# A change to a kernel

A Trainium2 kernel in Tile for eight cores. Each change is traced through the code before it is run; then its result is given, and at the end why.

## The inputs

From the reference program:

~~~python
D_MODEL = 1024
BATCH = 1
SEQ = 512
DEPTH = 2
CHUNK = 64
N_MIXERS = 2
N_MLSTM = (DEPTH + 1) // 2
N_RGLRU = DEPTH // 2
ML_HEADS = 8
ML_QK_DIM = D_MODEL // 2 // ML_HEADS
ML_V_DIM = D_MODEL // ML_HEADS
ML_QK = ML_HEADS * ML_QK_DIM
ML_V = ML_HEADS * ML_V_DIM
ML_IN = 2 * ML_QK + 2 * ML_V + 2 * ML_HEADS
GATE_CAP = 15.0
ML_M_INIT = -1e30
LRU_WIDTH = D_MODEL
LRU_BLOCKS = 4
LRU_BLOCK = LRU_WIDTH // LRU_BLOCKS
CONV_WIDTH = 4
LRU_C = 8.0
_FF_RAW = -(-8 * D_MODEL // 3)
D_FF = -(-_FF_RAW // 256) * 256
EPS = 1e-6
kernel_name = "hybrid_mlstm_rglru_trunk"
~~~

The reference program's inputs, by name, type and shape, before any split over the cores:

~~~text
x: bfloat16 [1, 512, 1024]
ml_w_in: bfloat16 [1, 1024, 3088]
ml_b_if: bfloat16 [1, 16]
ml_head_norm: bfloat16 [1, 1024]
ml_w_out: bfloat16 [1, 1024, 1024]
lru_w_in: bfloat16 [1, 1024, 2048]
lru_conv_w: bfloat16 [1, 4, 1024]
lru_conv_b: bfloat16 [1, 1024]
lru_w_gate_a: bfloat16 [1, 4, 256, 256]
lru_b_gate_a: bfloat16 [1, 1024]
lru_w_gate_x: bfloat16 [1, 4, 256, 256]
lru_b_gate_x: bfloat16 [1, 1024]
lru_lambda: bfloat16 [1, 1024]
lru_w_out: bfloat16 [1, 1024, 1024]
norm_pre_mix: bfloat16 [2, 1024]
norm_post_mix: bfloat16 [2, 1024]
norm_pre_ffn: bfloat16 [2, 1024]
norm_post_ffn: bfloat16 [2, 1024]
ffn_w_gate: bfloat16 [2, 1024, 2816]
ffn_w_up: bfloat16 [2, 1024, 2816]
ffn_w_down: bfloat16 [2, 2816, 1024]
~~~

## The kernel

This version passes the check below. Parts that the changes do not touch are left out, as marked.

~~~python
import math
from types import SimpleNamespace
import numpy as np
import concourse.bass as bass
from concourse import mybir
BF = mybir.dt.bfloat16
F32 = mybir.dt.float32
I32 = mybir.dt.int32
ALU = mybir.AluOpType
ACTF = mybir.ActivationFunctionType
AX8 = ("core_a", "core_b", "hbm")
G8 = [list(range(8))]
S, D, NB, EPS = 512, 1024, 4, 1e-6
EPS_MAIN = 1.0669231414794922e-05
EPS_REST = EPS * D / 32 - 3 * EPS_MAIN
NCH = 4
T = S // NCH
OT = T // 8
BPC = T // 128
KT = D // 128
DFF = 352
MT = [(0, 128), (128, 128), (256, 96)]
QKVO = 386
def input_shard_spec():
# ... lines 25 to 36 left out
    }
def kernel(tc, ins, outs):
    nc = tc.nc
    with (
        tc.sbuf_pool(name="const", bufs=1) as cp,
        tc.sbuf_pool(name="work", bufs=2) as wp,
        tc.psum_pool(name="ps", bufs=7) as pp,
        tc.psum_pool(name="warm", bufs=1) as warm,
    ):
        Kernel(tc, nc, ins, outs, cp, wp, pp, warm).run()
class Tile:
    def __init__(self, pool, shape, dt, name, tag, bufs, ready=0.0):
        self.pool, self.shape, self.dt, self.name, self.tag, self.bufs = pool, list(shape), dt, name, tag, bufs
        self.ready, self.real, self.log, self.psum = ready, None, [], tag == "ps"
        self.ids = np.arange(int(np.prod(shape[1:]))).reshape(shape[1:])
    def alloc(self):
        if self.real is None:
            if self.tag == "ps":
                self.real = self.pool.tile(self.shape, self.dt, name="ps", tag="ps")
            else:
                self.real = self.pool.tile(self.shape, self.dt, name=self.name, tag=self.tag, bufs=self.bufs)
        return self.real
    def __getitem__(self, idx):
        rest = idx[1:] if isinstance(idx, tuple) else ()
        mask = np.zeros(self.ids.size, bool)
        mask[np.atleast_1d(self.ids[rest]).ravel()] = True
        return View(self, [("__getitem__", (idx,), {})], mask)
class View:
    def __init__(self, tile, steps, mask):
        self.tile, self.steps, self.mask = tile, steps, mask
    def _more(self, name, *a, **k):
        return View(self.tile, self.steps + [(name, a, k)], self.mask)
    def __getitem__(self, idx):
        return self._more("__getitem__", idx)
    def rearrange(self, *a, **k):
        return self._more("rearrange", *a, **k)
    def unsqueeze(self, *a):
        return self._more("unsqueeze", *a)
    def to_broadcast(self, *a):
        return self._more("to_broadcast", *a)
    def bitcast(self, *a):
        return self._more("bitcast", *a)
    def real(self):
        v = self.tile.alloc()
        for n, a, k in self.steps:
            v = getattr(v, n)(*a, **k)
        return v
    @property
    def n(self):
        return int(self.mask.sum())
class Op:
    def __init__(self, eng, fn, reads, writes, dur, lat, table, key):
        self.eng, self.fn, self.dur, self.lat, self.table, self.key = eng, fn, dur, lat, table, key
        self.reads, self.writes, self.preds, self.succs = reads, writes, [], []
        self.start = self.end = None
LOAD = 1.3
WQK, WV, WO, MLO = 6.4, 8.2, 9.7, 10.8
TANH = {(0, 3), (1, 0)}
COLD = 3.5
RATE = 1750
BIAS = {
    "front": (12.0, 8.0, 4.0, 0.0),
    "ffn0": (12.0, 8.0, 4.0, 0.0),
    "lru": (12.0, 8.0, 4.0, 0.0),
    "ffn1": (12.0, 8.0, 4.0, 0.0),
    "final": (12.0, 8.0, 4.0, 0.0),
}
NLE, EXPT, SQRT, SILU = "natural_log_exp_and_others", "exp_and_others", "sqrt_and_others", "silu_and_others"
class Schedule:
    def __init__(self):
        self.ops, self.key, self.group, self.after = [], ("front", 0), None, None
        self.group_last = {}
    def add(self, eng, fn, reads, writes, dur, lat, table=None, pre=0.0):
        op = Op(eng, fn, reads, writes, dur, lat, table, self.key)
        preds = {}
        for views, is_w in ((reads, False), (writes, True)):
            for v in views:
                for other, mask, w in v.tile.log:
                    bank = v.tile.psum and "PE" in (eng, other.eng)
                    turn = v.tile.psum and other.eng != eng
                    if (w or is_w or turn) and other is not op and (bank or turn or (mask & v.mask).any()):
                        raw = w and not is_w
                        lag = other.lat if raw else (0.0 if other.eng == eng else other.lat)
                        preds[other] = max(preds.get(other, 0.0), lag + pre)
        if eng == "PE" and self.group is not None:
            before = self.group_last.get(self.group)
            if before is not None:
                preds.setdefault(before, 0.0)
            self.group_last[self.group] = op
        if self.after is not None:
            preds.setdefault(self.after, 0.0)
        op.preds = list(preds.items())
        for o, lag in op.preds:
            o.succs.append((op, lag))
        for views, is_w in ((reads, False), (writes, True)):
            for v in views:
                v.tile.log.append((op, v.mask, is_w))
        self.ops.append(op)
        return op
# ... lines 136 to 149 left out
        ready = {}
        done = []
        table = NLE
# ... lines 153 to 213 left out
class Engine:
    def __init__(self, sched, name, real):
        self._s, self._name, self._real = sched, name, real
    def __getattr__(self, method):
        def call(*args, **kw):
# ... lines 219 to 226 left out
            dur, lat = cost(self._name, method, writes, reads)
            def fn():
                r = lambda a: a.real() if isinstance(a, View) else a
                return getattr(self._real, method)(*[r(a) for a in args], **{k: r(a) for k, a in kw.items()})
            return self._s.add(self._name, fn, reads, writes, dur, lat, table)
        return call
def cost(eng, method, writes, reads):
    n = writes[0].n
    every = reads + writes
# ... lines 236 to 241 left out
    if eng == "DVE":
# ... lines 243 to 247 left out
        return (0.125 if psum else 0.06) + n * per, 0.13
    if eng == "ACT":
        return 0.13 + n / 1190.0, 0.1
    return 0.12 + n / 480.0, 0.1
class Kernel:
    def __init__(self, tc, nc, ins, outs, cp, wp, pp, warm):
        self.tc, self.hw, self.ins, self.out = tc, nc, ins, outs[0]
        self.cp, self.wp, self.pp = cp, wp, pp
        self.sched = Schedule()
        self.warm = warm.tile([128, 512], F32, name="warm")
        self.nc = SimpleNamespace(
            tensor=Engine(self.sched, "PE", nc.tensor),
            vector=Engine(self.sched, "DVE", nc.vector),
            scalar=Engine(self.sched, "ACT", nc.scalar),
            gpsimd=Engine(self.sched, "POOL", nc.gpsimd),
        )
    def ps(self, shape, dt=F32):
        return Tile(self.pp, shape, dt, "ps", "ps", 7)
    def c(self, shape, dt, name):
        return Tile(self.cp, shape, dt, name, name, 1)
    def w(self, shape, dt, name, bufs=2):
        return Tile(self.wp, shape, dt, name, name, bufs)
    def loaded(self, shape, dt, name, ready):
        t = Tile(self.cp, shape, dt, name, name, 1, ready)
        t.alloc()
        return t
    def load(self):
        nc, ins = self.hw, self.ins
        sp, act = nc.sync, nc.scalar
        def get(eng, tile, key, src):
            eng.dma_start(out=tile.real[key], in_=src)
        x = ins["x"]
        w = ins["ml_w_in"][0].rearrange("(k p) n -> p k n", p=128)
        self.xow = {0: self.loaded([OT, D], BF, "xow0", 3.2), 1: self.loaded([(NCH - 1) * OT, D], BF, "xow1", 4.6)}
        self.g0r = self.loaded([9, 128], BF, "g0r", 2.65)
        self.wqk = self.loaded([128, KT, 128], BF, "wqk", WQK)
        self.wv = self.loaded([128, KT, 130], BF, "wv", WV)
        self.wo = self.loaded([128, KT, 128], BF, "wo", WO)
        self.bif = self.loaded([1, 2], BF, "bif", 5.0)
        self.mlo = self.loaded([128, D], BF, "mlo", MLO)
        A = slice(None)
        bi = ins["ml_b_if"]
        get(act, self.g0r, (slice(0, 8), A), ins["norm_pre_mix"][0].rearrange("(k p) -> k p", p=128))
        get(act, self.g0r, (slice(8, 9), A), ins["ml_head_norm"][0:1, :])
        act.preload_act_table_set(NLE)
        pid = sp.partition_id()
        get(sp, self.xow[0], (A, A), x[0, bass.ds(sp.snap(pid * OT), OT), :])
        apid = act.partition_id()
        for c in range(1, NCH):
            e, p = (sp, pid) if c == 1 else (act, apid)
            get(e, self.xow[1], (slice((c - 1) * OT, c * OT), A), x[0, bass.ds(e.snap(p * OT) + c * T, OT), :])
        get(sp, self.wv, (A, A, slice(128, 129)), w[:, :, bass.ds(pid + 3072, 1)])
        get(sp, self.wv, (A, A, slice(129, 130)), w[:, :, bass.ds(pid + 3080, 1)])
        h128 = sp.snap(pid * 128)
        get(sp, self.wv, (A, A, slice(0, 128)), w[:, :, bass.ds(h128 + 1024, 128)])
        h64 = act.snap(apid * 64)
        get(act, self.wqk, (A, A, slice(0, 64)), w[:, :, bass.ds(h64, 64)])
        get(act, self.wqk, (A, A, slice(64, 128)), w[:, :, bass.ds(h64 + 512, 64)])
        get(sp, self.bif, (A, slice(0, 1)), bi[0:1, bass.ds(pid, 1)])
        get(sp, self.bif, (A, slice(1, 2)), bi[0:1, bass.ds(pid + 8, 1)])
        get(sp, self.wo, (A, A, A), w[:, :, bass.ds(h128 + 2048, 128)])
        get(sp, self.mlo, (A, A), ins["ml_w_out"][0])
        vr = self.vrows = self.loaded([128, 128], BF, "vrows", 15.5)
        nc.gpsimd.memset(vr.real[:], 0.0)
        def row(i, n, src):
            get(sp, vr, (slice(i, i + n), A), src)
        names = ["norm_pre_mix", "norm_post_mix", "norm_pre_ffn", "norm_post_ffn"]
        for i, nm in enumerate(names):
            row(16 * i, 16, ins[nm].rearrange("l (k p) -> (l k) p", p=128))
        cw = ins["lru_conv_w"][0]
        sib = sp.snap((pid // 2) * 256 + (128 - (pid % 2) * 128))
        row(64, 4, cw[:, bass.ds(h128, 128)])
        row(68, 4, cw[:, bass.ds(sib, 128)])
        row(72, 1, ins["lru_conv_b"][:, bass.ds(h128, 128)])
        row(73, 1, ins["lru_conv_b"][:, bass.ds(sib, 128)])
        row(74, 1, ins["lru_b_gate_a"][:, :])
        row(75, 1, ins["lru_b_gate_x"][:, :])
        row(76, 1, ins["lru_lambda"][:, :])
        self.fg, self.fu, self.fd = [None] * 2, [None] * 2, [None] * 2
        def load_ffn(l, ready):
            for nm, lst in (("gate", self.fg), ("up", self.fu)):
                t = lst[l] = self.loaded([128, KT, DFF], BF, f"f{nm}{l}", ready + (2.2 if nm == "up" else 0.0))
                get(sp, t, (A, A, A), ins[f"ffn_w_{nm}"][l].rearrange("(k p) n -> p k n", p=128))
            t = self.fd[l] = self.loaded([128, 3, D], BF, f"fd{l}", ready + 4.4)
            for m, (o, n) in enumerate(MT):
                get(sp, t, (slice(0, n), m, A), ins["ffn_w_down"][l, o:o + n, :])
        load_ffn(0, 19.8)
        self.pid, self.h128, self.sib = pid, h128, sib
        self.half = sp.snap((pid % 2) * 128)
        self.other = sp.snap(128 - (pid % 2) * 128)
        self.later_weights()
    def later(self, shape, name):
        return Tile(self.cp, shape, BF, name, name, 1)
    def later_weights(self):
        ins, h128 = self.ins, self.h128
        lw = ins["lru_w_in"][0].rearrange("(k p) n -> p k n", p=128)
        self.lwi = [self.later([128, KT, 128], f"lwi{i}") for i in range(3)]
        self.lg = [self.later([128, 2, 128], f"lg{i}") for i in range(2)]
        self.lwo = self.later([128, D], "lwo")
        p = self.pieces = [
            [(t[:], lw[:, :, bass.ds(o, 128)])] for t, o in zip(self.lwi, (h128 + 1024, self.sib + 1024, h128))
        ]
        small = []
        for t, nm in zip(self.lg, ("lru_w_gate_a", "lru_w_gate_x")):
            small += [(t[:, i, :], ins[nm][0, 0][bass.ds(o, 128), :]) for i, o in enumerate((self.half, self.other))]
        p.append(small)
        p.append([(self.lwo[:], ins["lru_w_out"][0])])
        for lst, nm in ((self.fg, "gate"), (self.fu, "up")):
            t = lst[1] = self.later([128, KT, DFF], f"f{nm}1")
            src = ins[f"ffn_w_{nm}"][1].rearrange("(k p) n -> p k n", p=128)
            p += [[(t[:, k:k + 2, :], src[:, k:k + 2, :])] for k in range(0, KT, 2)]
        t = self.fd[1] = self.later([128, 3, D], "fd1")
        p += [[(t[0:n, m, :], ins["ffn_w_down"][1, o:o + n, :])] for m, (o, n) in enumerate(MT)]
    def trickle(self):
        if not self.pieces:
            return
        gate = next(op for op in reversed(self.sched.ops) if op.eng == "CC")
        for view, src in self.pieces.pop(0):
            def fn(view=view, src=src):
                dma = self.hw.sync.dma_start(out=view.real(), in_=src)
                self.tc.add_manual_dep(
                    dma.ins, gate.inst.ins.name,
                    mybir.DependencyInfo(mybir.DependencyClass.Sync, mybir.DependencyReason.DATA),
                    reason="weights between the exchanges",
                )
            self.sched.after = gate
            self.sched.add("SP", fn, [], [view], max(view.n * 256 / 180e3, 0.3), 2.0)
            self.sched.after = None
    def consts(self):
        nc = self.nc
        gp, V = nc.gpsimd, nc.vector
        wz = self.c([128, 512], BF, "wz")
        V.memset(wz[:], 0.0)
        ones = self.c([128, 128], F32, "ones")
        V.memset(ones[:], 1.0)
        self.ones = ones
        self.rmean = self.c([128, 128], BF, "rmean")
        V.memset(self.rmean[:], 1.0 / D)
        self.onesb = self.c([1, 128], BF, "onesb")
        V.memset(self.onesb[:], 1.0)
        self.epsr = self.c([128, 3 * OT], BF, "epsr")
        V.memset(self.epsr[0:96, :], EPS_MAIN)
        V.memset(self.epsr[96:128, :], EPS_REST)
        idf = self.c([128, 128], F32, "idf")
        gp.affine_select(out=idf[:], in_=ones[:], pattern=[[-1, 128]], compare_op=ALU.is_equal,
                         fill=0.0, base=0, channel_multiplier=1)
        self.idf = idf
        self.idb = self.c([128, 128], BF, "idb")
        V.tensor_copy(self.idb[:], idf[:])
        self.um = self.c([128, 128], F32, "um")
        gp.affine_select(out=self.um[:], in_=ones[:], pattern=[[1, 128]], compare_op=ALU.is_ge,
                         fill=0.0, base=0, channel_multiplier=-1)
        self.mask = self.c([128, 128], F32, "mask")
        gp.memset(self.mask[:], 0.0)
        gp.affine_select(out=self.mask[:], in_=self.mask[:], pattern=[[1, 128]], compare_op=ALU.is_ge,
                         fill=1e30, base=0, channel_multiplier=-1)
        self.floor = self.c([128, 1], F32, "floor")
        gp.memset(self.floor[:], -1e30)
        self.p80 = self.c([128, 1], F32, "p80")
        gp.memset(self.p80[:], 80.0)
        self.m15 = self.c([128, 1], F32, "m15")
        gp.memset(self.m15[:], -15.0)
        self.mhalf = self.c([128, 1], F32, "mhalf")
        gp.memset(self.mhalf[:], -0.5)
        self.va = []
        for b in range(NB):
            va = self.c([128, 129], BF, f"va{b}")
            gp.memset(va[:, 128:129], 1.0)
            self.va.append(va)
        self.wz = wz
    def rsqrt(self, x, shp, name, times_x=None):
        V = self.nc.vector
        y0 = self.w(shp, F32, name + "_y", 3)
        V.tensor_scalar(out=y0[:].bitcast(I32), in0=x.bitcast(I32), scalar1=-0.5, scalar2=float(0x5F3759DF),
                        op0=ALU.mult, op1=ALU.add)
        a = self.w(shp, F32, name + "_a", 3)
        V.tensor_tensor(out=a[:], in0=x, in1=y0[:], op=ALU.mult)
        b = self.w(shp, F32, name + "_b", 3)
        V.tensor_tensor(out=b[:], in0=a[:], in1=y0[:], op=ALU.mult)
        q = self.w(shp, F32, name + "_q", 3)
        V.scalar_tensor_tensor(out=q[:], in0=b[:], scalar=-10.0 / 3.0, in1=b[:], op0=ALU.add, op1=ALU.mult)
        r = times_x or self.w(shp, F32, name + "_r", 3)
        V.scalar_tensor_tensor(out=r[:], in0=q[:], scalar=5.0, in1=(a if times_x else y0)[:], op0=ALU.add, op1=ALU.mult)
        return r
    def vectors(self):
        nc = self.nc
        V, A = nc.vector, nc.scalar
        p = self.ps([128, 128], BF)
        nc.tensor.transpose(p[:], self.vrows[:], self.idb[:])
        v = self.v = self.c([128, 128], F32, "vcols")
        V.tensor_copy(v[:], p[:])
        self.hba = self.c([128, 2], F32, "hba")
        V.tensor_scalar(out=self.hba[:], in0=v[:, 74:76], scalar1=0.5, scalar2=None, op0=ALU.mult)
        lam = v[:, 76:77]
        t = self.lamt = self.c([128, 6], F32, "lamt")
        V.scalar_tensor_tensor(out=t[:, 0:1], in0=lam, scalar=-1.0, in1=lam, op0=ALU.mult, op1=ALU.max)
        A.activation(t[:, 1:2], t[:, 0:1], ACTF.Exp, scale=-1.0, table=NLE)
        A.activation(t[:, 2:3], t[:, 1:2], ACTF.Ln, bias=1.0, table=NLE)
        V.tensor_scalar(out=t[:, 3:4], in0=lam, scalar1=0.0, scalar2=None, op0=ALU.min)
        self.ls4 = self.c([128, 3], F32, "ls4")
        V.tensor_tensor(out=t[:, 4:5], in0=t[:, 3:4], in1=t[:, 2:3], op=ALU.subtract)
        for i, s in enumerate((4.0, -4.0, 8.0)):
            V.tensor_scalar(out=self.ls4[:, i:i + 1], in0=t[:, 4:5], scalar1=s, scalar2=None, op0=ALU.mult)
    def conv_diag(self):
        self.cd = self.c([128, 8, 128], BF, "cdiag")
        for i in range(8):
            self.nc.vector.tensor_scalar(out=self.cd[:, i, :], in0=self.idb[:], scalar1=self.v[:, 64 + i:65 + i],
                                         scalar2=None, op0=ALU.mult)
    def gain_bc(self, kind, layer):
        i = 16 * kind + 8 * layer
        return self.v[:, i:i + 8].unsqueeze(2).to_broadcast([128, 8, OT])
    def gain0(self):
        nc = self.nc
        pg = self.ps([128, 10], BF)
        nc.tensor.transpose(pg[:, 0:9], self.g0r[:], self.idb[0:9, 0:9])
        self.g0 = self.c([128, 10], F32, "g0")
        nc.vector.tensor_copy(self.g0[:, 0:9], pg[:, 0:9])
        nc.gpsimd.tensor_scalar(out=self.g0[:, 9:10], in0=self.g0[:, 8:9], scalar1=1.0 / math.sqrt(EPS),
                                scalar2=None, op0=ALU.mult)
    def own_norm(self, lo, n):
        nc = self.nc
        self.set_stage("front", lo)
        w = n * OT
        p = self.ps([128, KT, w], BF)
        for k in range(KT):
            nc.tensor.transpose(p[:, k, :], self.xow[lo][:, k * 128:(k + 1) * 128], self.idb[0:w, 0:w])
        xo = self.c([128, KT, w], F32, f"xo{lo}")
        sq = self.c([128, KT, w], BF, f"xsq{lo}")
        if lo == 0:
            nc.vector.tensor_copy(xo[:], p[:])
            nc.vector.tensor_tensor(out=sq[:], in0=xo[:], in1=xo[:], op=ALU.mult)
        else:
            nc.scalar.copy(xo[:], p[:])
            nc.scalar.activation(sq[:], p[:], ACTF.Square)
        st = self.ps([128, w])
        for k in range(KT):
            nc.tensor.matmul(st[:], self.rmean[:], sq[:, k, :], start=(k == 0), stop=(k == KT - 1))
            if k == 0:
                nc.tensor.matmul(st[:], self.rmean[:], self.epsr[:, 0:w], start=False, stop=False)
        og = self.c([128, KT, w], F32, f"xog{lo}")
        nc.gpsimd.tensor_tensor(out=og[:], in0=xo[:], in1=self.g0[:, 0:8].unsqueeze(2).to_broadcast([128, KT, w]),
                                op=ALU.mult)
        r = self.rsqrt(st[:], [128, w], f"xr{lo}")
        for c in range(lo, lo + n):
            a = slice((c - lo) * OT, (c - lo + 1) * OT)
            self.set_stage("front", c)
            y = self.w([128, KT, OT], BF, f"ny{c}")
            nc.vector.scalar_tensor_tensor(out=y[:], in0=og[:, :, a], scalar=0.375,
                                           in1=r[:, a].unsqueeze(1).to_broadcast([128, KT, OT]),
                                           op0=ALU.mult, op1=ALU.mult)
            self.h[c] = xo[:, :, a]
            self.g[c] = self.gather(c, y[:].rearrange("p k t -> p (k t)"), "g")
    def gates(self, c):
        nc = self.nc
        V, A, PE = nc.vector, nc.scalar, nc.tensor
        sl = slice(c * BPC, (c + 1) * BPC)
        xT = self.w([128, KT, 8, OT], BF, "xT")
        (V if c < 2 else nc.gpsimd).tensor_copy(xT[:], self.g[c][:].rearrange("p r (k t) -> p k r t", k=KT))
        p = self.ps([128, 130])
        for k in range(KT):
            PE.matmul(p[:], xT[:, k].rearrange("p r t -> p (r t)"), self.wv[:, k, :],
                      start=(k == 0), stop=False)
        PE.matmul(p[:, 128:130], self.onesb[0:1, :], self.bif[:], start=False, stop=True)
        e = self.w([128, 2], F32, "ge")
        A.activation(e[:], p[:, 128:130], ACTF.Exp, scale=2.0 / 15.0, table=NLE)
        A.copy(self.va[c][:, 0:128], p[:, 0:128])
        V.tensor_scalar(out=e[:], in0=e[:], scalar1=1e30, scalar2=1.0, op0=ALU.min, op1=ALU.add)
        rc = self.w([128, 2], F32, "grc")
        V.reciprocal(rc[:], e[:])
        ef = self.w([128, BPC], F32, "ef")
        A.activation(ef[:], rc[:, 1:2], ACTF.Exp, scale=30.0, bias=self.m15[:], table=NLE)
        nlf = self.nlf[c] = self.w([128, BPC], F32, "nlf")
        A.activation(nlf[:], ef[:], ACTF.Ln, bias=1.0, table=NLE)
        V.tensor_scalar(out=self.li[:, sl], in0=rc[:, 0:1], scalar1=-30.0, scalar2=15.0, op0=ALU.mult, op1=ALU.add)
        if c + 1 < NCH:
            nc.gpsimd.tensor_tensor(out=self.cs[:, c + 1:c + 2], in0=self.cs[:, c:c + 1], in1=nlf[:], op=ALU.add)
    def gate_rows(self, c):
        nc = self.nc
        V, A, PE = nc.vector, nc.scalar, nc.tensor
        nlf = self.nlf[c]
        sl = slice(c * BPC, (c + 1) * BPC)
        gab = self.ps([128, T])
        for j in range(BPC):
            b = c * BPC + j
# ... lines 532 to 540 left out
        V.scalar_tensor_tensor(out=self.gcolb[:, sl], in0=cum[:, 0:BPC], scalar=-math.log(8.0), in1=self.li[:, sl],
                               op0=ALU.add, op1=ALU.add)
        mrow = self.mrow
        V.tensor_tensor_scan(out=mrow[:, c * T:(c + 1) * T], data0=gab[:],
                             data1=self.floor[:].to_broadcast([128, T]),
                             initial=-1e30 if c == 0 else mrow[:, c * T - 1:c * T], op0=ALU.max, op1=ALU.max)
        self.cum = cum
    def gate_floor(self, c):
        nc = self.nc
        cum = self.cum
        sl = slice(c * BPC, (c + 1) * BPC)
        nc.tensor.matmul(cum[:, BPC:2 * BPC], self.mrow[0:1, c * T:(c + 1) * T], self.ones[0:1, 0:1],
                         start=True, stop=True)
        cumS = self.w([128, BPC], F32, "cumS")
        nc.vector.tensor_scalar(out=cumS[:], in0=cum[:, 0:BPC], scalar1=2.0, scalar2=None, op0=ALU.mult)
        nc.scalar.activation(self.enm[:, sl], cum[:, BPC:2 * BPC], ACTF.Exp, scale=-2.0, bias=cumS[:], table=NLE)
    def proj(self, b):
        nc = self.nc
        V, A = nc.vector, nc.scalar
        sl = slice(b * 128, (b + 1) * 128)
        p = [self.ps([128, 128]) for _ in range(2)]
        for i, w in enumerate((self.wqk, self.wo)):
            for k in range(KT):
                nc.tensor.matmul(p[i][:], w[:, k, :], self.rhs(self.g[b], k), start=(k == 0), stop=(k == KT - 1))
        V.tensor_copy(self.qkT[:, 0, sl], p[0][0:64, :])
        A.copy(self.qkT[:, 1, sl], p[0][64:128, :])
        A.activation(self.og[:, b, :], p[1][:], ACTF.Relu, bias=self.p80[:])
    def out_gate(self, c):
        nc = self.nc
        A = nc.scalar
        og = self.og[:, c * BPC:(c + 1) * BPC, :]
        e = self.w([128, BPC, 128], F32, "oge")
        A.activation(e[:], og, ACTF.Exp, scale=-1.0, bias=self.p80[:], table=NLE)
        A.activation(e[:], e[:], ACTF.Ln, bias=1.0, table=NLE)
        A.activation(og, e[:], ACTF.Exp, scale=-1.0, table=NLE)
    def front(self):
        nc = self.nc
        self.nlf = {}
        self.qkT = self.c([64, 2, S], BF, "qkT")
        self.og = self.c([128, NB, 128], F32, "og")
        self.li = self.c([128, NB], F32, "li")
        self.cs = self.c([128, NB], F32, "cs")
        nc.gpsimd.memset(self.cs[:, 0:1], 0.0)
        self.gcolb = self.c([128, NB], F32, "gcolb")
        self.enm = self.c([128, NB], F32, "enm")
        self.mrow = self.c([128, S], F32, "mrow")
        self.h = [None] * NCH
        self.gain0()
        self.own_norm(0, 1)
        self.own_norm(1, NCH - 1)
        for c in range(NCH):
            self.set_stage("front", c)
            self.gates(c)
            for b in range(c * BPC, (c + 1) * BPC):
                self.proj(b)
            self.gate_rows(c)
            self.gate_floor(c)
            self.out_gate(c)
            self.attention(c)
            if c == 0:
                self.vectors()
    def attention(self, c):
        nc = self.nc
        V, A = nc.vector, nc.scalar
# ... lines 605 to 607 left out
        for i in range((c + 1) * BPC):
            j0 = max(0, i - c * BPC)
            n = T - j0 * 128
            lo = t0 + j0 * 128
            ee = self.w([128, T], F32, "ee", 4)
            bias = self.gcolb[:, i:i + 1]
            if i >= c * BPC:
                mm = self.w([128, 128], F32, "mm")
                (V if c == 0 else nc.gpsimd).tensor_tensor(out=mm[:], in0=self.mrow[:, lo:lo + 128], in1=self.mask[:], op=ALU.add)
                A.activation(ee[:, 0:128], mm[:], ACTF.Exp, scale=-1.0, bias=bias, table=NLE)
                if n > 128:
                    A.activation(ee[:, 128:n], self.mrow[:, lo + 128:t0 + T], ACTF.Exp, scale=-1.0, bias=bias, table=NLE)
            else:
                A.activation(ee[:, :n], self.mrow[:, lo:t0 + T], ACTF.Exp, scale=-1.0, bias=bias, table=NLE)
            sc = self.ps([128, T])
            nc.tensor.matmul(sc[:, :n], self.qkT[:, 1, i * 128:(i + 1) * 128], self.qkT[:, 0, lo:t0 + T],
                             start=True, stop=True)
            pt = self.w([128, T], BF, "pT", 6)
            V.tensor_tensor(out=pt[:, :n], in0=ee[:, :n], in1=sc[:, :n], op=ALU.mult)
            pT[i] = (pt, j0)
        yT = self.w([128, T], BF, "yT")
        pv = self.ps([128, BPC, 129])
        dn = self.w([128, BPC], F32, "dn")
        ssq = self.w([128, BPC], F32, "ssq")
        for j, b in enumerate(blocks):
            for i in range(b + 1):
                pt, j0 = pT[i]
                o = (j - j0) * 128
                nc.tensor.matmul(pv[:, j, :], pt[:, o:o + 128], self.va[i][:], start=(i == 0), stop=(i == b))
        for j in range(BPC):
            jk = self.w([128, 128], F32, "sqj2")
            A.activation(jk[:], pv[:, j, 0:128], ACTF.Square, scale=1.0 / math.sqrt(128.0 * EPS), accum_out=ssq[:, j:j + 1])
        A.activation(dn[:], pv[:, :, 128], ACTF.Square)
        ms = self.w([128, BPC], F32, "ms")
        V.scalar_tensor_tensor(out=ms[:], in0=dn[:], scalar=self.enm[:, c:c + 1], in1=ssq[:], op0=ALU.max, op1=ALU.add)
        fac = self.w([128, BPC], F32, "fac")
        nc.gpsimd.tensor_tensor(out=fac[:], in0=ms[:], in1=self.mhalf[:], op=ALU.pow)
        pt = self.ps([128, T], BF)
        for j, b in enumerate(blocks):
            y = self.w([128, 128], BF, "y")
            A.activation(y[:], pv[:, j, 0:128], ACTF.Copy, scale=fac[:, j:j + 1])
            nc.tensor.transpose(pt[:, j * 128:(j + 1) * 128], y[:], self.idb[:])
        V.scalar_tensor_tensor(out=yT[:], in0=pt[:], scalar=self.g0[:, 9:10], in1=self.og[:, c, :],
                               op0=ALU.mult, op1=ALU.mult)
        self.project_out(c, [(yT[:], self.mlo[:])])
    def project_out(self, c, terms):
        self.sched.group = ("out", c)
        nc = self.nc
        send = self.w([128, 8, KT, OT], BF, f"send{c}")
        for q, (d0, dn) in enumerate(((0, 2), (2, 2), (4, 2), (6, 1), (7, 1))):
            p = self.ps([128, dn, T])
            for dd in range(dn):
                for n, (rhs, w) in enumerate(terms):
                    nc.tensor.matmul(p[:, dd, :], w[:, (d0 + dd) * 128:(d0 + dd + 1) * 128], rhs,
                                     start=(n == 0), stop=(n == len(terms) - 1))
            dst = send[:, :, d0:d0 + dn, :].rearrange("p s d t -> p d s t")
            src = p[:].rearrange("p d (s t) -> p d s t", s=8)
            if q == 3:
                nc.vector.tensor_copy(dst, src)
            else:
                nc.scalar.copy(dst, src)
        self.sched.group = None
        self.o[c] = self.reduce_scatter(c, send)
        if self.sched.key[0] in ("front", "ffn0"):
            for _ in range(1 if self.sched.key[0] == "front" else 2):
                self.trickle()
    def reduce_scatter(self, c, send):
        o = self.w([128, KT * OT], BF, f"rs{c}")
        sent, ov = send[:], o[:]
        def fn():
            sv, ot = sent.real().rearrange("p s d t -> p (s d t)"), ov.real()
            with self.tc.collective(replica_groups=G8, shared_outs=[ot], shared_ins=[sv], sems=1,
                                    stream=f"rs{c}") as cc:
                inc = cc.remote_dma_broadcast_einops(ot, sv, remote_sem=cc.sems[0],
                                                     reduce="R p (S f) -> S p f", op=ALU.add)
                cc.wait_inc(cc.sems[0], inc, acquire=[ot], acquire_for_writing=[sv])
                return cc.last_trigger
        self.sched.add("CC", fn, [sent], [ov], 2.4, 0.1, pre=0.7)
        return o
    def gather(self, c, src, nm, pattern="R p f -> S p R f", shape=(128, 8, KT * OT), **sizes):
        g = self.w(shape, BF, f"{nm}{c}")
        gv = g[:]
        def fn():
            gt = gv.real()
            with self.tc.collective(replica_groups=G8, shared_outs=[gt], sems=1, stream=f"ag{c}") as cc:
                inc = cc.remote_dma_broadcast_einops(gt, src.real(), remote_sem=cc.sems[0],
                                                     repeat=pattern, sizes=sizes or None)
                cc.wait_inc(cc.sems[0], inc, acquire=[gt])
                return cc.last_trigger
        self.sched.add("CC", fn, [src], [gv], 1.6, 0.1)
        return g
    def mean_sq(self, src):
        nc = self.nc
        sq = self.w([128, KT * OT], BF, "nsq", 3)
        nc.scalar.activation(sq[:], src, ACTF.Square)
        p = self.ps([128, OT])
        for k in range(KT):
            nc.tensor.matmul(p[:], self.rmean[:], sq[:, k * OT:(k + 1) * OT], start=(k == 0), stop=(k == KT - 1))
            if k == 0:
                nc.tensor.matmul(p[:], self.rmean[:], self.epsr[:, 0:OT], start=False, stop=False)
        return p
    def inv_rms(self, p):
        return self.rsqrt(p[:], [128, OT], "nr")[:].unsqueeze(1).to_broadcast([128, KT, OT])
    def add_norm(self, c, o, kind, layer, dtype=F32):
        nc = self.nc
        o3 = o[:].rearrange("p (k t) -> p k t", k=KT)
        p = self.mean_sq(o[:])
        og = self.w([128, KT, OT], F32, "n_og", 3)
        nc.gpsimd.tensor_tensor(out=og[:], in0=o3, in1=self.gain_bc(kind, layer), op=ALU.mult)
        r = self.inv_rms(p)
        t = self.w([128, KT, OT], F32, "n_t", 3)
        nc.vector.scalar_tensor_tensor(out=t[:], in0=og[:], scalar=0.375, in1=r, op0=ALU.mult, op1=ALU.mult)
        hn = self.w([128, KT, OT], dtype, f"h{c}" if dtype == F32 else f"hb{c}")
        nc.vector.tensor_tensor(out=hn[:], in0=t[:], in1=self.h[c], op=ALU.add)
        self.h[c] = hn[:]
    def norm(self, c, post, pre):
        nc = self.nc
        self.add_norm(c, self.o[c], *post)
# ... lines 726 to 735 left out
    def rhs(self, g, k):
        return g[:, :, k * OT:(k + 1) * OT]
    def ffn(self, c, layer):
        self.sched.group = ("in", c)
        nc = self.nc
        V, A = nc.vector, nc.scalar
# ... lines 742 to 762 left out
    def rglru_setup(self):
        self.upad = []
        for h in range(2):
            self.upad.append([self.c([128, 3 + T], BF, f"up{h}_{c}") for c in range(NCH)])
        for h in range(2):
            self.nc.gpsimd.memset(self.upad[h][0][:, 0:3], 0.0)
        self.hlast = None
    def rglru(self, c):
        self.sched.group = ("in", c)
        nc = self.nc
        V, A = nc.vector, nc.scalar
# ... lines 774 to 784 left out
        pg = self.ps([128, T])
# ... lines 786 to 809 left out
        V.scalar_tensor_tensor(out=m2[:], in0=e2[:], scalar=1.0, in1=t2[:], op0=ALU.add, op1=ALU.mult)
        iu = self.w([128, T], F32, "l_iu")
        V.scalar_tensor_tensor(out=iu[:], in0=thi[:], scalar=1.0, in1=uc[0][:], op0=ALU.add, op1=ALU.mult)
        gt = self.w([128, T], F32, "l_gt")
        A.copy(gt[:], pg[:])
        sq = self.w([128, T], F32, "l_sq")
# ... lines 816 to 827 left out
        V.scalar_tensor_tensor(out=gg[:], in0=tg[:], scalar=1.0, in1=gt[:], op0=ALU.add, op1=ALU.mult)
        bb = self.w([128, T], F32, "l_b")
        V.scalar_tensor_tensor(out=bb[:], in0=mu[:], scalar=0.375, in1=iu[:], op0=ALU.mult, op1=ALU.mult)
        hs = self.w([128, T], F32, "l_h")
        V.tensor_tensor_scan(out=hs[:], data0=a[:], data1=bb[:],
                             initial=0.0 if self.hlast is None else self.hlast, op0=ALU.mult, op1=ALU.add)
        self.hlast = hs[:, T - 1:T]
        y = self.w([128, T], BF, "l_y")
        V.scalar_tensor_tensor(out=y[:], in0=hs[:], scalar=0.25, in1=gg[:], op0=ALU.mult, op1=ALU.mult)
# ... lines 837 to 846 left out
        def store():
            dst = self.out[0, c * T:(c + 1) * T, :].rearrange("t (k d) -> t k d", k=8)
            self.hw.sync.dma_start(out=dst, in_=g.real[:])
        self.sched.add("SP", store, [g[:]], [], 0.6, 2.5)
    def run(self):
        E = mybir.EngineType
# ... lines 853 to 876 left out
        table = None
        pe, queued = 0.5, None
        with self.tc.manual_schedule(engines={E.PE, E.Activation, E.DVE}):
            for op in self.sched.order():
# ... lines 881 to 889 left out
                if op.eng in ("POOL", "CC"):
                    if queued is not None:
                        self.tc.add_manual_dep(
# ... lines 893 to 897 left out
    def keep_clock(self, gap, rate):
        z = self.wz.real
        n = int(gap * rate / 512 + 0.5)
        for _ in range(n):
            self.hw.tensor.matmul(self.warm[:], z[:, 0:128], z[:], start=True, stop=True)
    def set_stage(self, stage, c):
        self.sched.key = (stage, c)
~~~

## The check

Each version is built for the chip and then run in the instruction-level simulator with its race detector on. The run must end, and the outputs must be finite and agree with the reference within bounds. A version can fail by a data race, a semaphore race, a deadlock, NaN or inf, wrong values, a read of memory that it has not written, or a refusal by the build. The simulator fills memory that was never written with NaN and refuses most reads of bytes that still belong to an earlier tile. Tile gives a tile its slot at its first write; tiles of one tag take their slots in the order in which the code first writes them, while other ready work may be reordered; a deadlock over slots is found when the kernel is built.

## Change 1, to the kernel above

~~~diff
--- before.py
+++ after.py
@@ -90,7 +90,7 @@
         self.reads, self.writes, self.preds, self.succs = reads, writes, [], []
         self.start = self.end = None
 LOAD = 1.3
-WQK, WV, WO, MLO = 6.4, 8.2, 9.7, 10.8
+WQK, WV = 6.4, 8.2
 TANH = {(0, 3), (1, 0)}
 COLD = 3.5
 RATE = 1750
@@ -278,60 +278,39 @@
             eng.dma_start(out=tile.real[key], in_=src)
         x = ins["x"]
         w = ins["ml_w_in"][0].rearrange("(k p) n -> p k n", p=128)
-        self.xow = {0: self.loaded([OT, D], BF, "xow0", 3.2), 1: self.loaded([(NCH - 1) * OT, D], BF, "xow1", 4.6)}
-        self.g0r = self.loaded([9, 128], BF, "g0r", 2.65)
+        self.xow = {0: self.loaded([OT, D], BF, "xow0", 3.2), 1: self.loaded([(NCH - 1) * OT, D], BF, "xow1", 3.9)}
+        self.xq = self.loaded([128, NCH, 64], BF, "xq", 3.2)
+        self.g0r = self.loaded([8, 128], BF, "g0r", 3.5)
+        self.hnr = self.loaded([1, 128], BF, "hnr", 7.0)
         self.wqk = self.loaded([128, KT, 128], BF, "wqk", WQK)
         self.wv = self.loaded([128, KT, 130], BF, "wv", WV)
-        self.wo = self.loaded([128, KT, 128], BF, "wo", WO)
+        self.wo = self.later([128, KT, 128], "wo")
         self.bif = self.loaded([1, 2], BF, "bif", 5.0)
-        self.mlo = self.loaded([128, D], BF, "mlo", MLO)
+        self.mlo = self.later([128, D], "mlo")
         A = slice(None)
         bi = ins["ml_b_if"]
-        get(act, self.g0r, (slice(0, 8), A), ins["norm_pre_mix"][0].rearrange("(k p) -> k p", p=128))
-        get(act, self.g0r, (slice(8, 9), A), ins["ml_head_norm"][0:1, :])
         act.preload_act_table_set(NLE)
+        apid = act.partition_id()
         pid = sp.partition_id()
         get(sp, self.xow[0], (A, A), x[0, bass.ds(sp.snap(pid * OT), OT), :])
-        apid = act.partition_id()
+        get(act, self.xq, (A, A, A), x[0].rearrange("(c t) (j e) -> (t j) c e", c=NCH, e=64)[bass.ds(act.snap(apid * 128), 128), :, :])
+        get(act, self.g0r, (A, A), ins["norm_pre_mix"][0].rearrange("(k p) -> k p", p=128))
         for c in range(1, NCH):
-            e, p = (sp, pid) if c == 1 else (act, apid)
-            get(e, self.xow[1], (slice((c - 1) * OT, c * OT), A), x[0, bass.ds(e.snap(p * OT) + c * T, OT), :])
-        get(sp, self.wv, (A, A, slice(128, 129)), w[:, :, bass.ds(pid + 3072, 1)])
-        get(sp, self.wv, (A, A, slice(129, 130)), w[:, :, bass.ds(pid + 3080, 1)])
-        h128 = sp.snap(pid * 128)
-        get(sp, self.wv, (A, A, slice(0, 128)), w[:, :, bass.ds(h128 + 1024, 128)])
+            get(sp, self.xow[1], (slice((c - 1) * OT, c * OT), A), x[0, bass.ds(sp.snap(pid * OT) + c * T, OT), :])
         h64 = act.snap(apid * 64)
         get(act, self.wqk, (A, A, slice(0, 64)), w[:, :, bass.ds(h64, 64)])
         get(act, self.wqk, (A, A, slice(64, 128)), w[:, :, bass.ds(h64 + 512, 64)])
+        h128 = sp.snap(pid * 128)
+        get(sp, self.wv, (A, A, slice(0, 128)), w[:, :, bass.ds(h128 + 1024, 128)])
+        get(sp, self.wv, (A, A, slice(128, 129)), w[:, :, bass.ds(pid + 3072, 1)])
+        get(sp, self.wv, (A, A, slice(129, 130)), w[:, :, bass.ds(pid + 3080, 1)])
         get(sp, self.bif, (A, slice(0, 1)), bi[0:1, bass.ds(pid, 1)])
         get(sp, self.bif, (A, slice(1, 2)), bi[0:1, bass.ds(pid + 8, 1)])
-        get(sp, self.wo, (A, A, A), w[:, :, bass.ds(h128 + 2048, 128)])
-        get(sp, self.mlo, (A, A), ins["ml_w_out"][0])
-        vr = self.vrows = self.loaded([128, 128], BF, "vrows", 15.5)
-        nc.gpsimd.memset(vr.real[:], 0.0)
-        def row(i, n, src):
-            get(sp, vr, (slice(i, i + n), A), src)
-        names = ["norm_pre_mix", "norm_post_mix", "norm_pre_ffn", "norm_post_ffn"]
-        for i, nm in enumerate(names):
-            row(16 * i, 16, ins[nm].rearrange("l (k p) -> (l k) p", p=128))
-        cw = ins["lru_conv_w"][0]
+        get(sp, self.hnr, (A, A), ins["ml_head_norm"][0:1, :])
+        self.h128, self.w_in = h128, w
+        self.vrows = self.c([128, 128], BF, "vrows")
+        self.nc.gpsimd.memset(self.vrows[:], 0.0)
         sib = sp.snap((pid // 2) * 256 + (128 - (pid % 2) * 128))
-        row(64, 4, cw[:, bass.ds(h128, 128)])
-        row(68, 4, cw[:, bass.ds(sib, 128)])
-        row(72, 1, ins["lru_conv_b"][:, bass.ds(h128, 128)])
-        row(73, 1, ins["lru_conv_b"][:, bass.ds(sib, 128)])
-        row(74, 1, ins["lru_b_gate_a"][:, :])
-        row(75, 1, ins["lru_b_gate_x"][:, :])
-        row(76, 1, ins["lru_lambda"][:, :])
-        self.fg, self.fu, self.fd = [None] * 2, [None] * 2, [None] * 2
-        def load_ffn(l, ready):
-            for nm, lst in (("gate", self.fg), ("up", self.fu)):
-                t = lst[l] = self.loaded([128, KT, DFF], BF, f"f{nm}{l}", ready + (2.2 if nm == "up" else 0.0))
-                get(sp, t, (A, A, A), ins[f"ffn_w_{nm}"][l].rearrange("(k p) n -> p k n", p=128))
-            t = self.fd[l] = self.loaded([128, 3, D], BF, f"fd{l}", ready + 4.4)
-            for m, (o, n) in enumerate(MT):
-                get(sp, t, (slice(0, n), m, A), ins["ffn_w_down"][l, o:o + n, :])
-        load_ffn(0, 19.8)
         self.pid, self.h128, self.sib = pid, h128, sib
         self.half = sp.snap((pid % 2) * 128)
         self.other = sp.snap(128 - (pid % 2) * 128)
@@ -342,6 +321,7 @@
         ins, h128 = self.ins, self.h128
         lw = ins["lru_w_in"][0].rearrange("(k p) n -> p k n", p=128)
         self.lwi = [self.later([128, KT, 128], f"lwi{i}") for i in range(3)]
+        self.fg, self.fu, self.fd = [None] * 2, [None] * 2, [None] * 2
         self.lg = [self.later([128, 2, 128], f"lg{i}") for i in range(2)]
         self.lwo = self.later([128, D], "lwo")
         p = self.pieces = [
@@ -358,11 +338,31 @@
             p += [[(t[:, k:k + 2, :], src[:, k:k + 2, :])] for k in range(0, KT, 2)]
         t = self.fd[1] = self.later([128, 3, D], "fd1")
         p += [[(t[0:n, m, :], ins["ffn_w_down"][1, o:o + n, :])] for m, (o, n) in enumerate(MT)]
-    def trickle(self):
-        if not self.pieces:
-            return
-        gate = next(op for op in reversed(self.sched.ops) if op.eng == "CC")
-        for view, src in self.pieces.pop(0):
+    def front_weights(self):
+        ins, h128, sib = self.ins, self.h128, self.sib
+        first, last = self.pre[0], self.pre[-1]
+        self.fetch(first, [(self.wo[:], self.w_in[:, :, bass.ds(h128 + 2048, 128)])])
+        self.fetch(last, [(self.mlo[:], ins["ml_w_out"][0])])
+        names = ["norm_pre_mix", "norm_post_mix", "norm_pre_ffn", "norm_post_ffn"]
+        rows = [(16 * i, 16, ins[nm].rearrange("l (k p) -> (l k) p", p=128)) for i, nm in enumerate(names)]
+        cw = ins["lru_conv_w"][0]
+        rows += [(64, 4, cw[:, bass.ds(h128, 128)]), (68, 4, cw[:, bass.ds(sib, 128)]),
+                 (72, 1, ins["lru_conv_b"][:, bass.ds(h128, 128)]), (73, 1, ins["lru_conv_b"][:, bass.ds(sib, 128)]),
+                 (74, 1, ins["lru_b_gate_a"][:, :]), (75, 1, ins["lru_b_gate_x"][:, :]), (76, 1, ins["lru_lambda"][:, :])]
+        vr = self.vrows
+        def fn():
+            for i, n, src in rows:
+                self.hw.sync.dma_start(out=vr.real[i:i + n, :], in_=src)
+        self.sched.after = last
+        self.sched.add("SP", fn, [], [vr[:]], 0.4 * len(rows), 2.0)
+        self.sched.after = None
+        for lst, nm in ((self.fg, "gate"), (self.fu, "up")):
+            t = lst[0] = self.later([128, KT, DFF], f"f{nm}0")
+            self.fetch(last, [(t[:], ins[f"ffn_w_{nm}"][0].rearrange("(k p) n -> p k n", p=128))])
+        t = self.fd[0] = self.later([128, 3, D], "fd0")
+        self.fetch(last, [(t[0:n, m, :], ins["ffn_w_down"][0, o:o + n, :]) for m, (o, n) in enumerate(MT)])
+    def fetch(self, gate, pieces):
+        for view, src in pieces:
             def fn(view=view, src=src):
                 dma = self.hw.sync.dma_start(out=view.real(), in_=src)
                 self.tc.add_manual_dep(
@@ -373,6 +373,11 @@
             self.sched.after = gate
             self.sched.add("SP", fn, [], [view], max(view.n * 256 / 180e3, 0.3), 2.0)
             self.sched.after = None
+    def trickle(self):
+        if not self.pieces:
+            return
+        gate = next(op for op in reversed(self.sched.ops) if op.eng == "CC")
+        self.fetch(gate, self.pieces.pop(0))
     def consts(self):
         nc = self.nc
         gp, V = nc.gpsimd, nc.vector
@@ -388,6 +393,12 @@
         self.epsr = self.c([128, 3 * OT], BF, "epsr")
         V.memset(self.epsr[0:96, :], EPS_MAIN)
         V.memset(self.epsr[96:128, :], EPS_REST)
+        ind = self.c([128, OT], F32, "ind")
+        gp.affine_select(out=ind[:], in_=ones[:, 0:OT], pattern=[[-16, OT]], compare_op=ALU.is_ge,
+                         fill=0.0, base=0, channel_multiplier=1)
+        gp.affine_select(out=ind[:], in_=ind[:], pattern=[[16, OT]], compare_op=ALU.is_ge,
+                         fill=0.0, base=15, channel_multiplier=-1)
+        self.ind = ind
         idf = self.c([128, 128], F32, "idf")
         gp.affine_select(out=idf[:], in_=ones[:], pattern=[[-1, 128]], compare_op=ALU.is_equal,
                          fill=0.0, base=0, channel_multiplier=1)
@@ -458,43 +469,51 @@
         return self.v[:, i:i + 8].unsqueeze(2).to_broadcast([128, 8, OT])
     def gain0(self):
         nc = self.nc
-        pg = self.ps([128, 10], BF)
-        nc.tensor.transpose(pg[:, 0:9], self.g0r[:], self.idb[0:9, 0:9])
-        self.g0 = self.c([128, 10], F32, "g0")
-        nc.vector.tensor_copy(self.g0[:, 0:9], pg[:, 0:9])
-        nc.gpsimd.tensor_scalar(out=self.g0[:, 9:10], in0=self.g0[:, 8:9], scalar1=1.0 / math.sqrt(EPS),
-                                scalar2=None, op0=ALU.mult)
+        pg = self.ps([128, 8], BF)
+        nc.tensor.transpose(pg[:], self.g0r[:], self.idb[0:8, 0:8])
+        self.g0 = self.c([128, 8], F32, "g0")
+        nc.vector.tensor_copy(self.g0[:], pg[:])
+    def head_gain(self):
+        nc = self.nc
+        p = self.ps([128, 1])
+        nc.tensor.matmul(p[:], self.hnr[:], self.onesb[:, 0:1], start=True, stop=True)
+        self.hn = self.c([128, 1], F32, "hn")
+        nc.vector.tensor_scalar(out=self.hn[:], in0=p[:], scalar1=1.0 / math.sqrt(EPS), scalar2=None, op0=ALU.mult)
     def own_norm(self, lo, n):
         nc = self.nc
+        V, A = nc.vector, nc.scalar
         self.set_stage("front", lo)
         w = n * OT
+        st = self.ps([128, w])
+        nc.tensor.matmul(st[:], self.rmean[:], self.epsr[:, 0:w], start=True, stop=False)
+        for i in range(n):
+            jk = self.w([128, 64], F32, "xjk")
+            ssq = self.w([128, 1], F32, "xssq", 4)
+            A.activation(jk[:], self.xq[:, lo + i, :], ACTF.Square, scale=1.0 / math.sqrt(D), accum_out=ssq[:])
+            nc.tensor.matmul(st[:, i * OT:(i + 1) * OT], ssq[:].to_broadcast([128, 128]), self.ind[:],
+                             start=False, stop=(i == n - 1))
         p = self.ps([128, KT, w], BF)
         for k in range(KT):
             nc.tensor.transpose(p[:, k, :], self.xow[lo][:, k * 128:(k + 1) * 128], self.idb[0:w, 0:w])
         xo = self.c([128, KT, w], F32, f"xo{lo}")
-        sq = self.c([128, KT, w], BF, f"xsq{lo}")
+        og = self.c([128, KT, w], F32, f"xog{lo}")
+        gain = self.g0[:].unsqueeze(2).to_broadcast([128, KT, w])
         if lo == 0:
-            nc.vector.tensor_copy(xo[:], p[:])
-            nc.vector.tensor_tensor(out=sq[:], in0=xo[:], in1=xo[:], op=ALU.mult)
+            V.tensor_copy(xo[:], p[:])
+            V.tensor_tensor(out=og[:], in0=xo[:], in1=gain, op=ALU.mult)
         else:
-            nc.scalar.copy(xo[:], p[:])
-            nc.scalar.activation(sq[:], p[:], ACTF.Square)
-        st = self.ps([128, w])
-        for k in range(KT):
-            nc.tensor.matmul(st[:], self.rmean[:], sq[:, k, :], start=(k == 0), stop=(k == KT - 1))
-            if k == 0:
-                nc.tensor.matmul(st[:], self.rmean[:], self.epsr[:, 0:w], start=False, stop=False)
-        og = self.c([128, KT, w], F32, f"xog{lo}")
-        nc.gpsimd.tensor_tensor(out=og[:], in0=xo[:], in1=self.g0[:, 0:8].unsqueeze(2).to_broadcast([128, KT, w]),
-                                op=ALU.mult)
-        r = self.rsqrt(st[:], [128, w], f"xr{lo}")
+            A.copy(xo[:], p[:])
+            nc.gpsimd.tensor_tensor(out=og[:], in0=xo[:], in1=gain, op=ALU.mult)
+        ln = self.w([128, w], F32, f"xln{lo}", 1)
+        A.activation(ln[:], st[:], ACTF.Ln, table=NLE)
+        r = self.w([128, w], F32, f"xr{lo}", 1)
+        A.activation(r[:], ln[:], ACTF.Exp, scale=-0.5, table=NLE)
         for c in range(lo, lo + n):
             a = slice((c - lo) * OT, (c - lo + 1) * OT)
             self.set_stage("front", c)
             y = self.w([128, KT, OT], BF, f"ny{c}")
-            nc.vector.scalar_tensor_tensor(out=y[:], in0=og[:, :, a], scalar=0.375,
-                                           in1=r[:, a].unsqueeze(1).to_broadcast([128, KT, OT]),
-                                           op0=ALU.mult, op1=ALU.mult)
+            self.pre.append(V.tensor_tensor(out=y[:], in0=og[:, :, a],
+                                            in1=r[:, a].unsqueeze(1).to_broadcast([128, KT, OT]), op=ALU.mult))
             self.h[c] = xo[:, :, a]
             self.g[c] = self.gather(c, y[:].rearrange("p k t -> p (k t)"), "g")
     def gates(self, c):
@@ -585,9 +604,13 @@
         self.enm = self.c([128, NB], F32, "enm")
         self.mrow = self.c([128, S], F32, "mrow")
         self.h = [None] * NCH
+        self.pre = []
         self.gain0()
         self.own_norm(0, 1)
         self.own_norm(1, NCH - 1)
+        self.front_weights()
+        self.set_stage("front", 0)
+        self.head_gain()
         for c in range(NCH):
             self.set_stage("front", c)
             self.gates(c)
@@ -647,7 +670,7 @@
             y = self.w([128, 128], BF, "y")
             A.activation(y[:], pv[:, j, 0:128], ACTF.Copy, scale=fac[:, j:j + 1])
             nc.tensor.transpose(pt[:, j * 128:(j + 1) * 128], y[:], self.idb[:])
-        V.scalar_tensor_tensor(out=yT[:], in0=pt[:], scalar=self.g0[:, 9:10], in1=self.og[:, c, :],
+        V.scalar_tensor_tensor(out=yT[:], in0=pt[:], scalar=self.hn[:], in1=self.og[:, c, :],
                                op0=ALU.mult, op1=ALU.mult)
         self.project_out(c, [(yT[:], self.mlo[:])])
     def project_out(self, c, terms):
~~~

### Trace

1. Hunks in order.
 (a) The constants `WO` and `MLO` go; `WQK, WV` stay.
 (b) `load`: new `xq` [128, 4, 64] BF and `hnr` [1, 128]; `g0r` shrinks to 8 rows; `wo` and `mlo` become `later` tiles. DMAs are reordered over SP and ACT, `vrows` becomes a scheduled tile, and the row loads and `load_ffn(0, ...)` leave.
 (c) `later_weights` creates `fg`, `fu`, `fd`.
 (d) `front_weights` and `fetch` are new; `trickle` calls `fetch`.
 (e) `consts` adds `ind` [128, OT] F32.
 (f) `gain0` uses 8 columns; `head_gain` makes `hn` [128, 1].
 (g) `own_norm` gets its sum of squares from `xq`, `ssq` (tag `xssq`, 4 slots) and `ind`, and r from Ln and Exp.
 (h) `front` sets `self.pre` and calls the new functions.
 (i) `attention` reads `self.hn`.

2. Late weights: is each written before it is read? `wo` is written by `self.fetch(first, [(self.wo[:], ...)])`, and `mlo`, `fg[0]`, `fu[0]`, `fd[0]` by fetches gated on `last`. `front_weights()` stands before the `for c in range(NCH)` loop holding `self.proj(b)`, so the log in `add` contains those writes when the matmuls are recorded. `view.real()` allocates on the DMA's write, and Tile derives the RAW wait. `later_weights` sets the three lists to `[None] * 2` and fills entry 1; `front_weights` fills entry 0 afterwards. Names and shapes match the removed loads.

3. Can the gate be unset? `call` ends with `return self._s.add(...)`, so `self.pre.append(V.tensor_tensor(...))` stores an Op. `own_norm(0, 1)` appends one and `own_norm(1, 3)` three, so `pre[0]` is chunk 0 and `pre[-1]` chunk 3. `self.sched.after = gate` makes the gate a predecessor. `gate.inst` is set in the hidden part of `run`; that cannot be decided here. The gates depend on x loads and the gain, none of which is a fetched weight, so no cycle shows.

4. `vrows`: `self.nc.gpsimd.memset(self.vrows[:], 0.0)` is now a scheduled op covering 128 rows. The SP op writes `vr[:]`, overlaps that log entry, and so comes after it; `vr.real` is therefore allocated when `fn` runs. Rows 0..76 are overwritten and 77..127 stay zero. The transpose in `vectors()` is recorded later, after chunk 0. The read of uninitialised bytes closes.

5. `gain0` and `head_gain`: `g0r` [8, 128] transposes with `idb[0:8, 0:8]` into [128, 8]. `hnr` [1, 128] against `onesb[:, 0:1]` [1, 1] contracts over one partition and gives [128, 1], the head norm as a column. The multiplier `1.0 / math.sqrt(EPS)` is the one formerly in `g0[:, 9:10]`. `attention` reads `self.hn[:]`, written earlier by `head_gain()`.

6. Accumulation in `st`: the epsilon matmul has `start=True` over all w columns and sets their bits. Each later matmul has `start=False` on columns `i * OT:(i + 1) * OT`, so it adds. The Trainium skill says a matmul without `first_mm` accumulates where the bit is set. The bank holds no other tile. The sum is (96·EPS_MAIN + 32·EPS_REST)/1024 = EPS. Both operands of the later matmuls are F32, so dtypes agree. The broadcast `ssq[:]` as stationary has step 0 along the free dimension; partitions still step one row, the layout the Trainium skill requires of dim 0.

7. Does `xq` hold the tokens this core normalises? T = 512/4 = 128 and OT = 128/8 = 16. `xow[0]` receives `x[0, bass.ds(sp.snap(pid * OT), OT), :]`, tokens 16·pid to 16·pid + 15. `xq` views x as `"(c t) (j e) -> (t j) c e"` with c = 4, e = 64, so t = 128 and j = 1024/64 = 16; the leading axis has 128·16 = 2048 rows, each token occupying 16. The slice is `bass.ds(act.snap(apid * 128), 128)`: 128 rows, that is 8 tokens, starting at token 8·pid.
 Core 0: tokens 0..7 of each chunk, needing 0..15. Core 3: rows 384..511, tokens 24..31, needing 48..63. Core 7: rows 896..1023, tokens 56..63, needing 112..127. All in bounds (1023 < 2048), so nothing refuses. Cross-check by size: 16 tokens × 1024 = 16384 elements, but a chunk of `xq` holds 128 × 64 = 8192. Half the data is missing.

8. Could `ind` compensate? The first select keeps p − 16t ≥ 0, the second 15 + 16t − p ≥ 0, so `ind[p, t]` is 1 where p // 16 = t. With p ≤ 127, t reaches 7. Columns t = 8..15 need p ≥ 128 and are entirely zero. `own_norm(0, 1)`: i = 0, columns 0..7 of `st` get the mean square of tokens 8·pid + t, and columns 8..15 keep EPS. `own_norm(1, 3)`: i = 0, 1, 2 repeat this at column offsets 0, 16 and 32. Nothing else writes `st`.

9. Consequence. For t = 8..15, `ln` = Ln(1e-6) ≈ −13.8 and r = Exp(6.9) ≈ 1000. Then `y = og * r` is the raw gained input times about 1000, where about 1/rms is wanted. For t = 0..7, cores 1..7 use another token's rms. `self.gather` sends these y to every core, so half the positions carry a wrong mixer input in every chunk.

10. Does it overflow? `ge` is Exp(2p/15), which may reach inf for p above some 660. `V.tensor_scalar(out=e[:], in0=e[:], scalar1=1e30, ..., op0=ALU.min` clamps it, and the reciprocal then stays finite. Scores about 1e6 times larger still fit fp32. `fac` divides the attention result by its own size. So the printed path stays finite where it can be followed; the hidden lines of `attention` and `norm` are not guessed at. The gates, the score weights and the output gate are not scale invariant, and later norms cannot undo them. Wrong finite outputs follow.

11. Remaining places: `xssq` has 4 slots, and at most three tiles are written in one call. `xjk` is only a junk output with two slots. The `xow[1]` loads use `(c - 1) * OT`, covering rows 0..47. The DMAs into `wv` write disjoint columns. Constant growth is small. No race or slot cycle shows.

12. Ranking: the half-covered `xq` together with empty `ind` columns is certain on every schedule, and it alters every chunk on every core. Inf on the way is possible in `ge` but clamped at once. The hidden gate handling is only an unknown. The forecast is a run that ends and disagrees with the reference.

Verdict before the run: it gives wrong values (chance of passing: 4 in 100).

### Result

The version produced NaN or inf.

~~~text
concourse.bass_interp.WorkerFailure: Worker process crashed during simulation: 1 (exit code 1), 2 (exit code 1), 4 (exit code 1), 5 (exit code 1), 8 (exit code 1)
Worker 1 raised bass_rust.NonfiniteError: dt.float32@ps_317_set+128:[[130, 128], [1, 2]]_acted has 32 nonfinite elements, 12.5%
(The other workers' errors are in this exception's `raised`, and on stderr.)
~~~

## Trying a fix

Steps 7 to 9 found it: `xq` and `ind` cover 8 of 16 tokens. On worker 1, columns 128:130 of a 130-wide `ps` tile are the gate inputs; 32 of 256 `Exp` values overflow before step 10's clamp. The repair needs 8 pieces of 128 per token.

~~~diff
--- before.py
+++ after.py
@@ -280,5 +280,5 @@
         w = ins["ml_w_in"][0].rearrange("(k p) n -> p k n", p=128)
         self.xow = {0: self.loaded([OT, D], BF, "xow0", 3.2), 1: self.loaded([(NCH - 1) * OT, D], BF, "xow1", 3.9)}
-        self.xq = self.loaded([128, NCH, 64], BF, "xq", 3.2)
+        self.xq = self.loaded([128, NCH, 128], BF, "xq", 3.2)
         self.g0r = self.loaded([8, 128], BF, "g0r", 3.5)
         self.hnr = self.loaded([1, 128], BF, "hnr", 7.0)
@@ -294,5 +294,5 @@
         pid = sp.partition_id()
         get(sp, self.xow[0], (A, A), x[0, bass.ds(sp.snap(pid * OT), OT), :])
-        get(act, self.xq, (A, A, A), x[0].rearrange("(c t) (j e) -> (t j) c e", c=NCH, e=64)[bass.ds(act.snap(apid * 128), 128), :, :])
+        get(act, self.xq, (A, A, A), x[0].rearrange("(c t) (j e) -> (t j) c e", c=NCH, e=128)[bass.ds(act.snap(apid * 128), 128), :, :])
         get(act, self.g0r, (A, A), ins["norm_pre_mix"][0].rearrange("(k p) -> k p", p=128))
         for c in range(1, NCH):
@@ -395,8 +395,8 @@
         V.memset(self.epsr[96:128, :], EPS_REST)
         ind = self.c([128, OT], F32, "ind")
-        gp.affine_select(out=ind[:], in_=ones[:, 0:OT], pattern=[[-16, OT]], compare_op=ALU.is_ge,
+        gp.affine_select(out=ind[:], in_=ones[:, 0:OT], pattern=[[-8, OT]], compare_op=ALU.is_ge,
                          fill=0.0, base=0, channel_multiplier=1)
-        gp.affine_select(out=ind[:], in_=ind[:], pattern=[[16, OT]], compare_op=ALU.is_ge,
-                         fill=0.0, base=15, channel_multiplier=-1)
+        gp.affine_select(out=ind[:], in_=ind[:], pattern=[[8, OT]], compare_op=ALU.is_ge,
+                         fill=0.0, base=7, channel_multiplier=-1)
         self.ind = ind
         idf = self.c([128, 128], F32, "idf")
@@ -488,5 +488,5 @@
         nc.tensor.matmul(st[:], self.rmean[:], self.epsr[:, 0:w], start=True, stop=False)
         for i in range(n):
-            jk = self.w([128, 64], F32, "xjk")
+            jk = self.w([128, 128], F32, "xjk")
             ssq = self.w([128, 1], F32, "xssq", 4)
             A.activation(jk[:], self.xq[:, lo + i, :], ACTF.Square, scale=1.0 / math.sqrt(D), accum_out=ssq[:])
~~~

With `e=128`, `apid * 128` starts at token 16·pid, and 128 rows are its 16 tokens. `ind` selects p // 8 = t, so every column of `st` receives a full mean square and r is 1/rms. `xq` grows by 512 bytes and `xjk` by 256 per slot, per partition. The build already passed; the main risk is a race or value error later in the run, hidden by the early stop. Chance of passing: 85 in 100.

The patched version passed the check.

The run confirms that the run ends with agreeing outputs once each core's 16 tokens per chunk are all summed; the patched version was not run on a chip. The patch cures the fault and adds no order. It gives up nothing the change set out to do: `xq` still supplies the sum of squares, with twice the bytes to load. The printed code shows no other place with this slip.

## Why change 1 failed

The deciding rule is the check's: a nonfinite result of an activation, here the `Exp` (`_acted` in the message), fails, even one that the next instruction clamps. The passing kernel has the same Exp and clamp; correctly normalised input protected them.

On a chip (not run) the clamp would bound the infinities, but the code still normalises half the tokens with r = 1000, so the results would be wrong there too.

The trace in hindsight. Steps 7 to 9 found the cause, and their counts of tokens and columns hold. Only step 9's "half the positions" is too low: just core 0's first 8 tokens get their own rms, so 120 of a chunk's 128 positions are scaled by a wrong factor, 64 of them by about 1000. Step 10 went wrong. It wrote that Exp "may reach inf for p above some 660", then closed on the clamp, and step 12 repeated "possible in `ge` but clamped at once".

The assumption was that an infinity removed by the next instruction does not count. The check lists NaN or inf as a failure of its own, beside wrong values.

Step 10 also left the size of p unestimated. Step 9's factor of about 1000 can turn a preactivation of order one into one beyond 665, and half of the 128 rows carry that factor. Inf on the way should therefore have ranked ahead of wrong outputs. The trace named no second fault, and the patched version's run showed none.

To carry over. When a change to a normalisation can leave its sum at EPS alone, carry the resulting scale to the first Exp downstream and compare it with the fp32 limit. A clamp after that Exp does not keep the check from failing at the Exp itself.
